# A change to a kernel

A Trainium2 kernel in Tile. Each change is traced through the code before it is run; then its result is given, and at the end why.

## The reference

~~~python
import math
import jax, jax.numpy as jnp
from jax import lax
import numpy as np
D_MODEL = 2048
BATCH = 1
SEQ = 1024
DEPTH = 1
ATT_HEADS = 8
ATT_QK_DIM = 64
ATT_V_DIM = 2 * ATT_QK_DIM
D_ATT = ATT_HEADS * ATT_V_DIM
D_ATT_QK = ATT_HEADS * 2 * ATT_QK_DIM
Q_BLOCK = 128
D_SSM = D_MODEL // 2
SSM_GROUP = 16
SSM_GROUPS = D_SSM // SSM_GROUP
SSM_STATE = 64
DT_MIN = 1e-3
DT_MAX = 1e-1
IN_SIZES = (D_ATT_QK, D_ATT_QK, D_ATT, D_ATT, D_SSM, D_SSM, D_MODEL, D_MODEL)
N_IN = sum(IN_SIZES)
RMS_EPS = 1e-6
kernel_name = "hybrid_diffattn_s5_gated_block"
def rms_norm(x, gain):
    xf = x.astype(jnp.float32)
    y = xf * lax.rsqrt(jnp.mean(xf * xf, axis=-1, keepdims=True) + RMS_EPS)
    return (y * gain.astype(jnp.float32)).astype(x.dtype)
def lambda_init_fn(layer_idx):
    return 0.8 - 0.6 * math.exp(-0.3 * layer_idx)
def diff_attention(q, k, v, lam):
    bsz, seq = q.shape[0], q.shape[1]
    n_blocks = seq // Q_BLOCK
    scale = ATT_QK_DIM ** -0.5
    q_blocks = q.reshape(bsz, n_blocks, Q_BLOCK, ATT_HEADS, 2, ATT_QK_DIM).swapaxes(0, 1)
    k_pos = jnp.arange(seq)
    def one_block(args):
        q_blk, blk = args
        s = jnp.einsum('bqhcd,bkhcd->bhcqk', q_blk, k).astype(jnp.float32) * scale
        q_pos = blk * Q_BLOCK + jnp.arange(Q_BLOCK)
        causal = k_pos[None, :] <= q_pos[:, None]
        s = jnp.where(causal, s, -jnp.inf)
        p = jax.nn.softmax(s, axis=-1)
        w = p[:, :, 0] - lam * p[:, :, 1]
        return jnp.einsum('bhqk,bkhe->bqhe', w.astype(v.dtype), v)
    out = lax.map(one_block, (q_blocks, jnp.arange(n_blocks)))
    return out.swapaxes(0, 1).reshape(bsz, seq, ATT_HEADS, ATT_V_DIM)
def s5_branch(u, lam_re, lam_im, log_dt, b_re, b_im, c_re, c_im, d_skip, w_glu, b_glu):
    f32 = jnp.float32
    bsz, seq, _ = u.shape
    uf = u.astype(f32).reshape(bsz, seq, SSM_GROUPS, SSM_GROUP)
    dt = jnp.exp(log_dt.astype(f32))[:, None]
    lr = lam_re.astype(f32)
    li = lam_im.astype(f32)
    mag = jnp.exp(lr * dt)
    ab_re = mag * jnp.cos(li * dt)
    ab_im = mag * jnp.sin(li * dt)
    nr = ab_re - 1.0
    ni = ab_im
    den = lr * lr + li * li
    coef_re = (nr * lr + ni * li) / den
    coef_im = (ni * lr - nr * li) / den
    br = b_re.astype(f32)
    bi = b_im.astype(f32)
    bb_re = coef_re[..., None] * br - coef_im[..., None] * bi
    bb_im = coef_re[..., None] * bi + coef_im[..., None] * br
    bu_re = jnp.einsum('bsgc,gpc->bsgp', uf, bb_re)
    bu_im = jnp.einsum('bsgc,gpc->bsgp', uf, bb_im)
    a_re = jnp.broadcast_to(ab_re[None, None], (1, seq, SSM_GROUPS, SSM_STATE))
    a_im = jnp.broadcast_to(ab_im[None, None], (1, seq, SSM_GROUPS, SSM_STATE))
    def combine(e1, e2):
        a1r, a1i, b1r, b1i = e1
        a2r, a2i, b2r, b2i = e2
        return (a2r * a1r - a2i * a1i,
                a2r * a1i + a2i * a1r,
                a2r * b1r - a2i * b1i + b2r,
                a2r * b1i + a2i * b1r + b2i)
    _, _, xs_re, xs_im = lax.associative_scan(combine, (a_re, a_im, bu_re, bu_im), axis=1)
    y = (jnp.einsum('bsgp,gcp->bsgc', xs_re, c_re.astype(f32))
         - jnp.einsum('bsgp,gcp->bsgc', xs_im, c_im.astype(f32)))
    y = y.reshape(bsz, seq, D_SSM) + d_skip.astype(f32) * u.astype(f32)
    y = jax.nn.gelu(y.astype(u.dtype))
    return y * jax.nn.sigmoid(y @ w_glu + b_glu)
def setup_inputs(seed: int = 0) -> dict:
    key = jax.random.key(seed)
    ks = jax.random.split(key, 24)
    f32 = jnp.float32
    L = DEPTH
    def nrm(k, shape, std):
        return jax.random.normal(k, shape, f32) * std
    n_idx = jnp.arange(SSM_STATE, dtype=f32)
    lam_re = -0.5 + nrm(ks[10], (L, SSM_GROUPS, SSM_STATE), 0.01)
    lam_im = math.pi * n_idx[None, None, :] + nrm(ks[11], (L, SSM_GROUPS, SSM_STATE), 0.01)
    log_dt = jax.random.uniform(ks[12], (L, SSM_GROUPS), f32,
                                minval=math.log(DT_MIN), maxval=math.log(DT_MAX))
    return {
        "x": jax.random.normal(ks[0], (BATCH, SEQ, D_MODEL), f32),
        "ln_gain": 1.0 + nrm(ks[1], (L, D_MODEL), 0.02),
        "w_in": nrm(ks[2], (L, D_MODEL, N_IN), D_MODEL ** -0.5),
        "q_norm_gain": 1.0 + nrm(ks[3], (L, ATT_QK_DIM), 0.02),
        "k_norm_gain": 1.0 + nrm(ks[4], (L, ATT_QK_DIM), 0.02),
        "lambda_q1": nrm(ks[5], (L, ATT_QK_DIM), 0.1),
        "lambda_k1": nrm(ks[6], (L, ATT_QK_DIM), 0.1),
        "lambda_q2": nrm(ks[7], (L, ATT_QK_DIM), 0.1),
        "lambda_k2": nrm(ks[8], (L, ATT_QK_DIM), 0.1),
        "subln_gain": 1.0 + nrm(ks[9], (L, ATT_V_DIM), 0.02),
        "ssm_lambda_re": lam_re,
        "ssm_lambda_im": lam_im,
        "ssm_log_dt": log_dt,
        "ssm_b_re": nrm(ks[13], (L, SSM_GROUPS, SSM_STATE, SSM_GROUP), (2.0 * SSM_GROUP) ** -0.5),
        "ssm_b_im": nrm(ks[14], (L, SSM_GROUPS, SSM_STATE, SSM_GROUP), (2.0 * SSM_GROUP) ** -0.5),
        "ssm_c_re": nrm(ks[15], (L, SSM_GROUPS, SSM_GROUP, SSM_STATE), (2.0 * SSM_STATE) ** -0.5),
        "ssm_c_im": nrm(ks[16], (L, SSM_GROUPS, SSM_GROUP, SSM_STATE), (2.0 * SSM_STATE) ** -0.5),
        "ssm_d": 1.0 + nrm(ks[17], (L, D_SSM), 0.1),
        "w_glu": nrm(ks[18], (L, D_SSM, D_SSM), D_SSM ** -0.5),
        "b_glu": nrm(ks[19], (L, D_SSM), 0.01),
        "w_proj_att": nrm(ks[20], (L, D_ATT, D_MODEL), D_ATT ** -0.5),
        "w_proj_ssm": nrm(ks[21], (L, D_SSM, D_MODEL), D_SSM ** -0.5),
        "w_out": nrm(ks[22], (L, D_MODEL, D_MODEL), D_MODEL ** -0.5),
    }
def reference(x, ln_gain, w_in, q_norm_gain, k_norm_gain, lambda_q1, lambda_k1, lambda_q2,
              lambda_k2, subln_gain, ssm_lambda_re, ssm_lambda_im, ssm_log_dt, ssm_b_re,
              ssm_b_im, ssm_c_re, ssm_c_im, ssm_d, w_glu, b_glu, w_proj_att, w_proj_ssm, w_out):
    bsz, seq, _ = x.shape
    splits = [int(s) for s in np.cumsum(IN_SIZES)[:-1]]
    for l in range(DEPTH):
        lam_init = lambda_init_fn(l)
        h = rms_norm(x, ln_gain[l])
        proj = h @ w_in[l]
        q, k, v, z_att, u, z_ssm, g_att, g_ssm = jnp.split(proj, splits, axis=-1)
        q = rms_norm(q.reshape(bsz, seq, ATT_HEADS, 2, ATT_QK_DIM), q_norm_gain[l])
        k = rms_norm(k.reshape(bsz, seq, ATT_HEADS, 2, ATT_QK_DIM), k_norm_gain[l])
        v = v.reshape(bsz, seq, ATT_HEADS, ATT_V_DIM)
        lam = (jnp.exp(jnp.sum(lambda_q1[l].astype(jnp.float32) * lambda_k1[l].astype(jnp.float32)))
               - jnp.exp(jnp.sum(lambda_q2[l].astype(jnp.float32) * lambda_k2[l].astype(jnp.float32)))
               + lam_init)
        attn = diff_attention(q, k, v, lam)
        attn = rms_norm(attn, subln_gain[l]) * (1.0 - lam_init)
        y_att = attn.reshape(bsz, seq, D_ATT) * jax.nn.silu(z_att)
        y_ssm = s5_branch(u, ssm_lambda_re[l], ssm_lambda_im[l], ssm_log_dt[l], ssm_b_re[l],
                          ssm_b_im[l], ssm_c_re[l], ssm_c_im[l], ssm_d[l], w_glu[l], b_glu[l])
        y_ssm = y_ssm.astype(x.dtype) * jax.nn.silu(z_ssm)
        merged = (jax.nn.sigmoid(g_att) * (y_att @ w_proj_att[l])
                  + jax.nn.sigmoid(g_ssm) * (y_ssm @ w_proj_ssm[l]))
        x = x + merged @ w_out[l]
    return x
_drawn_inputs = setup_inputs
def setup_inputs(seed=0):
    import zlib
    import numpy as np
    out = dict(_drawn_inputs(seed))
    spreads = {}
    factors = {'ln_gain': 4.846,
     'q_norm_gain': 8.0,
     'k_norm_gain': 8.0,
     'lambda_q1': 200.0,
     'lambda_q2': 3.864,
     'lambda_k2': 5.941,
     'subln_gain': 38.651,
     'ssm_lambda_re': 64.0,
     'ssm_lambda_im': 61.696,
     'ssm_log_dt': 62.12,
     'ssm_b_re': 64.0,
     'ssm_b_im': 64.0,
     'ssm_c_re': 64.0,
     'ssm_c_im': 64.0,
     'ssm_d': 4.386,
     'b_glu': 186.821}
    for name, (base, spread) in spreads.items():
        noise = np.random.default_rng([zlib.crc32(name.encode()), seed]).standard_normal(out[name].shape)
        drawn = base * np.exp(spread * noise) if base else spread * noise
        out[name] = __import__('jax').numpy.asarray(drawn.astype(out[name].dtype))
    for name, factor in factors.items():
        out[name] = (out[name] * factor).astype(out[name].dtype)
    return out
~~~

## The kernel

This version passes the check below. Parts that the changes do not touch are left out, as marked.

~~~python
import math
from contextlib import ExitStack
import concourse.bass as bass
import concourse.tile as tile
from concourse import mybir
from concourse._compat import with_exitstack
from concourse.masks import make_identity
F32 = mybir.dt.float32
F32R = mybir.dt.float32r
I32 = mybir.dt.int32
AF = mybir.ActivationFunctionType
ALU = mybir.AluOpType
AX = mybir.AxisListType
PSUM = bass.MemoryType.PSUM
DRAM = bass.MemoryType.DRAM
P = 128
S = 1024
DM = 2048
H = 8
KT = DM // P
NT = S // P
G = 64
CH = 16
NST = 64
TC = 8
NPAIR = G // 2
NP = 1
WT = 512
EPS = 1e-6
LAM_INIT = 0.8 - 0.6 * math.exp(-0.3 * 0)
NEG = -1.0e30
C_LNG = 0
C_GQ = C_LNG + KT
C_GK = C_GQ + 1
C_SUB = C_GK + 1
C_BGLU = C_SUB + 1
C_LRE = C_BGLU + 8
C_LIM = C_LRE + NPAIR
C_LDT = C_LIM + NPAIR
C_D = C_LDT + NPAIR
N_SMALL = C_D + NPAIR
@with_exitstack
def hybrid_block(ctx: ExitStack, tc: tile.TileContext, x_t, x_n, w_t, w_v, w_glu, w_pa, w_ps,
                 w_out, small, lams, ssm_bc, out, dbg=None):
    nc = tc.nc
    V, A, Q, T, D = nc.vector, nc.scalar, nc.gpsimd, nc.tensor, nc.sync
    def after(ins, other):
        tc.add_manual_dep(ins.ins, other.ins.name,
                          mybir.DependencyInfo(mybir.DependencyClass.Sync, mybir.DependencyReason.DATA),
                          reason="order of loads")
    const = ctx.enter_context(tc.tile_pool(name="const", bufs=1))
    dram = ctx.enter_context(tc.tile_pool(name="dram", bufs=1, space=DRAM))
    wpool = ctx.enter_context(tc.tile_pool(name="wpool", bufs=3))
    def split(hi, lo, src, eng=None):
        A.activation(hi, src, AF.Copy)
        (eng or V).tensor_tensor(lo, src, hi.bitcast(F32), ALU.subtract)
    def load_w(src, n):
        raw = wpool.tile([P, n, WT // n], F32, name="w_raw", tag="w_raw", bufs=2)
        D.dma_start(raw, src)
        hi = wpool.tile([P, n, WT // n], F32R, name="w_hi", tag="w_hi")
        lo = wpool.tile([P, n, WT // n], F32R, name="w_lo", tag="w_lo")
        split(hi, lo, raw)
        return hi, lo
    def newton_rsqrt(pool, y, v, n):
        s = pool.tile(list(v.shape), F32, name=n + "_s", tag=n + "_s", bufs=1)
        yi = y.bitcast(I32)
        V.tensor_scalar(yi, v.bitcast(I32), 1, None, ALU.arith_shift_right)
        V.tensor_scalar(yi, yi, -1.0, float(0x5F3759DF), ALU.mult, ALU.add)
        for _ in range(4):
            V.tensor_tensor(s, y, y, ALU.mult)
            V.tensor_tensor(s, s, v, ALU.mult)
            V.tensor_scalar(s, s, -0.5, 1.5, ALU.mult, ALU.add)
            V.tensor_tensor(y, y, s, ALU.mult)
    def exact_exp(pool, out_, x, n):
        sh = list(x.shape)
        xc = pool.tile(sh, F32, name=n + "xc")
        kf = pool.tile(sh, F32, name=n + "kf")
        r = pool.tile(sh, F32, name=n + "r")
        p = pool.tile(sh, F32, name=n + "p")
        ki = pool.tile(sh, I32, name=n + "ki")
# ... lines 81 to 96 left out
    def exact_sincos(pool, sn, cs, th, n):
        sh = list(th.shape)
        def new(m):
            return pool.tile(sh, F32, name=n + m)
# ... lines 101 to 141 left out
    def cmul(eng, ore, oim, are, aim, bre, bim, t1, t2):
        eng.tensor_tensor(t1, are, bre, ALU.mult)
        eng.tensor_tensor(t2, aim, bim, ALU.mult)
        eng.tensor_tensor(ore, t1, t2, ALU.subtract)
        eng.tensor_tensor(t1, are, bim, ALU.mult)
        eng.tensor_tensor(t2, aim, bre, ALU.mult)
        eng.tensor_tensor(oim, t1, t2, ALU.add)
    sm = const.tile([P, N_SMALL], F32, name="sm")
    ident = const.tile([P, P], F32, name="ident")
    idr = const.tile([P, P], F32R, name="idr")
    maskr = const.tile([P, P], F32R, name="maskr")
    ones2 = const.tile([P, 2], F32, name="ones2")
    blk2 = const.tile([P, 2], F32, name="blk2")
    gqk = const.tile([P, 1], F32, name="gqk")
    sub8 = const.tile([P, 1], F32, name="sub8")
    nlam = const.tile([P, 1], F32, name="nlam")
    rstd = const.tile([P, NT], F32, name="rstd")
    qkss = const.tile([P, 32, NT], F32, name="qkss")
    d_k = dram.tile([H, P, S], F32, name="d_k")
    d_qs = [dram.tile([H, P, S], F32, name=f"d_q{i}") for i in range(2)]
    d_ks = [dram.tile([H, P, S], F32, name=f"d_k{i}") for i in range(2)]
    d_vs = [dram.tile([S, 1024], F32, name=f"d_v{i}") for i in range(2)]
    d_za = dram.tile([H, P, S], F32, name="d_za")
    d_zs = dram.tile([8, P, S], F32, name="d_zs")
    d_ga = dram.tile([KT, P, S], F32, name="d_ga")
    d_gs = dram.tile([KT, P, S], F32, name="d_gs")
    d_yg = dram.tile([8, P, S], F32, name="d_yg")
    d_ys = dram.tile([8, P, S], F32, name="d_ys")
    d_ps = dram.tile([KT, P, S], F32, name="d_ps")
    d_o = dram.tile([H, P, S], F32, name="d_o")
    d_row = dram.tile([1, S], F32, name="d_row")
    d_rk = dram.tile([16, S], F32, name="d_rk")
    d_f = dram.tile([H, S], F32, name="d_f")
    d_kz = dram.tile([NPAIR, 32, 256], F32, name="d_kz")
    D.dma_start(sm, small)
    make_identity(nc, ident)
    V.memset(ones2, 1.0)
    V.memset(blk2, 0.0)
    V.memset(blk2[0:64, 0:1], 1.0)
    V.memset(blk2[64:128, 1:2], 1.0)
    with tc.tile_pool(name="mk", bufs=1) as mk:
        maskt = mk.tile([P, P], F32, name="maskt")
        V.memset(maskt, 0.0)
        Q.affine_select(out=maskt, in_=maskt, compare_op=ALU.is_ge, fill=NEG, base=0,
                        pattern=[[-1, P]], channel_multiplier=1)
        V.tensor_copy(maskr, maskt)
        V.tensor_copy(idr, ident)
    V.tensor_tensor(gqk, sm[:, C_GQ:C_GQ + 1], sm[:, C_GK:C_GK + 1], ALU.mult)
    V.tensor_scalar(gqk, gqk, 0.125, None, ALU.mult)
    V.tensor_scalar(sub8, sm[:, C_SUB:C_SUB + 1], 1.0 - LAM_INIT, None, ALU.mult)
    def act_half(pool, loader):
        ah = [pool.tile([P, 512], F32R, name="ah", tag=f"ah{k}") for k in range(8)]
        al = [pool.tile([P, 512], F32R, name="al", tag=f"al{k}") for k in range(8)]
        for k in range(8):
            loader(k, ah[k], al[k])
        return ah, al
    def proj_half(src, a, ps):
        ah, al = a
        for k in range(8):
            if k % 4 == 0:
                wh, wl = load_w(src[:, k:k + 4], 4)
            for n, (w, b) in enumerate(((wh, ah), (wh, al), (wl, ah))):
                T.matmul(ps, lhsT=w[:, k % 4], rhs=b[k], start=(k == 0 and n == 0), stop=(k == 7 and n == 2))
        return ps
    def glu_half(t, act, psum, tag, ev, tags):
        tk = slice(t * 512, (t + 1) * 512)
        def ld(k, hi, lo):
            r = ev.tile([P, 512], F32, name="r", tag=tags[0])
            D.dma_start(r, d_yg[k, :, tk])
            split(hi, lo, r)
        a = act_half(act, ld)
        for ct in range(8):
            ps = proj_half(w_glu[ct], a, psum.tile([P, 512], F32, name="pg", tag=tag))
            sg = ev.tile([P, 512], F32, name="sg", tag=tags[1])
            A.activation(sg, ps, AF.Sigmoid, bias=sm[:, C_BGLU + ct:C_BGLU + ct + 1])
            r = ev.tile([P, 512], F32, name="r", tag=tags[0])
            D.dma_start(r, d_yg[ct, :, tk])
            z = ev.tile([P, 512], F32, name="z", tag=tags[2])
            D.dma_start(z, d_zs[ct, :, tk])
            Q.tensor_tensor(r, r, sg, ALU.mult)
            Q.tensor_tensor(r, r, z, ALU.mult)
            D.dma_start(d_ys[ct, :, tk], r)
    with ExitStack() as pa_ctx:
        hpool = pa_ctx.enter_context(tc.tile_pool(name="hpool", bufs=1))
        hh = [hpool.tile([P, S], F32R, name=f"hh{k}") for k in range(KT)]
        hl = [hpool.tile([P, S], F32R, name=f"hl{k}") for k in range(KT)]
        rbc = hpool.tile([P, S], F32, name="rbc")
        ssm_ctx = ExitStack()
        par = ssm_ctx.enter_context(tc.tile_pool(name="par", bufs=1, side="right"))
        acc = pa_ctx.enter_context(tc.tile_pool(name="acc", bufs=4, space=PSUM))
        sps = pa_ctx.enter_context(tc.tile_pool(name="sps", bufs=1, space=PSUM))
        first = load_w(w_t[8, :, 0:4], 4)
        pw = par.tile([P, 2, NPAIR, 9], F32, name="pw")
        coef = par.tile([P, 2, NPAIR], F32, name="coef")
        r8 = par.tile([P, NPAIR], F32, name="r8")
        elo = par.tile([P, 2, NPAIR, 16], F32, name="elo")
        ehi = par.tile([P, 2, NPAIR, 8], F32, name="ehi")
        idc = par.tile([32, CH], F32, name="idc")
        bd = par.tile([P, NP, 2, 32], F32, name="bd")
        cbh = par.tile([P, NP, 2, 256], F32R, name="cbh")
        cbl = par.tile([P, NP, 2, 256], F32R, name="cbl")
        sst = par.tile([P, 2, NP, P], F32, name="sst")
        stg = pa_ctx.enter_context(tc.tile_pool(name="stg", bufs=2))
        with tc.tile_pool(name="pro", bufs=1) as pro:
            for k in range(KT):
                xr = pro.tile([P, S], F32, name="xr", tag="xr", bufs=4)
# ... lines 248 to 251 left out
            s2 = pro.tile([P, 2, NT], F32, name="s2")
            ss = pro.tile([P, NT], F32, name="ss")
            for t in range(NT):
                for i in range(2):
                    xn = pro.tile([P, S], F32, name="xn", tag="xr", bufs=4)
# ... lines 257 to 261 left out
            rt = sps.tile([NT, P], F32, name="rt", tag="tr", bufs=2)
            T.transpose(rt, rstd, ident)
            rts = pro.tile([NT, P], F32, name="rts")
# ... lines 265 to 267 left out
        def params():
            with tc.tile_pool(name="pro2", bufs=1, side="right") as pro:
                params_(pro)
        def params_(pro):
            lm = pro.tile([P, 4, 64], F32, name="lm")
            D.dma_start(lm, lams.to_broadcast([P, 4, 64]))
            lp = pro.tile([P, 2, 64], F32, name="lp")
            V.tensor_tensor(lp, lm[:, 0:2], lm[:, 2:4], ALU.mult)
            ls = pro.tile([P, 2], F32, name="ls")
            V.tensor_reduce(ls, lp, AX.X, ALU.add)
            le = pro.tile([P, 2], F32, name="le")
# ... lines 279 to 281 left out
            def new(n):
                return pro.tile([P, NPAIR], F32, name=n)
# ... lines 284 to 296 left out
            pt1 = pro.tile([P, NPAIR, 8], F32, name="pt1")
            pt2 = pro.tile([P, NPAIR, 8], F32, name="pt2")
# ... lines 299 to 348 left out
            zz = pro.tile([P, 1, P], F32, name="zz")
# ... lines 350 to 352 left out
        def proj_t(src, pre=None):
            ps = [acc.tile([P, 512], F32, name="acc", tag="acc") for _ in range(2)]
            for k4 in range(0, KT, 4):
                wh, wl = pre if pre is not None and k4 == 0 else load_w(src[:, k4:k4 + 4], 4)
                for j in range(4):
                    k = k4 + j
                    for n, (w, a) in enumerate(((wh, hh), (wh, hl), (wl, hh))):
                        for t in range(2):
                            T.matmul(ps[t], lhsT=w[:, j], rhs=a[k][:, t * 512:(t + 1) * 512],
                                     start=(k == 0 and n == 0), stop=(k == KT - 1 and n == 2))
            return ps
        def ssm_tile(ct, ut):
            unat = sp.tile([P, 8, TC, CH], F32, name="unat", tag="b1")
            utv = ut.rearrange("p (c j) -> p j c", j=TC)
            for b in range(2):
                tp = sps.tile([P, 4, P], F32, name="tp", tag="tr", bufs=2)
                for j in range(4):
                    T.transpose(tp[:, j], utv[:, TC - 1 - (4 * b + j)], ident)
                A.activation(unat[:, :, 4 * b:4 * b + 4, :].rearrange("p g j c -> p j g c"),
                             tp.rearrange("p j (g c) -> p j g c", c=CH), AF.Copy)
            ynat = sp.tile([P, TC, 8, CH], F32, name="ynat", tag="b2")
            for q in range(4):
                ssm_unit(ct, q, unat, ynat)
            yt = sp.tile([P, P, TC], F32, name="yt", tag="b1")
            for b in range(2):
                tp = sps.tile([P, 4, P], F32, name="tp", tag="tr", bufs=2)
                for j in range(4):
                    T.transpose(tp[:, j], ynat[:, 4 * b + j].rearrange("p g c -> p (g c)"), ident)
                A.activation(yt[:, :, 4 * b:4 * b + 4].rearrange("p c j -> p j c"), tp, AF.Copy)
            D.dma_start(d_yg[ct], yt.rearrange("p c j -> p (c j)"))
        def ssm_unit(ct, q, unat, ynat):
            p0 = ct * 4 + q
            pr = slice(p0, p0 + NP)
            tp = sps.tile([P, 2, P], F32, name="tp", tag="tr", bufs=2)
            for g in range(2):
                T.transpose(tp[:, g], unat[:, 2 * q + g].rearrange("p j c -> p (j c)"), ident)
            uh = sp.tile([P, 2, P], F32R, name="uh")
            ul = sp.tile([P, 2, P], F32R, name="ul")
            split(uh, ul, tp)
            bc = sp.tile([P, NP, 4, CH], F32, name="bc")
            D.dma_start(bc, ssm_bc[:, pr])
            bb = sp.tile([P, 2, NP, CH], F32, name="bb")
            s1 = sp.tile([P, NP, 9, CH], F32, name="s1")
            s2 = sp.tile([P, NP, 9, CH], F32, name="s2")
            cf = [coef[:, i, pr].unsqueeze(2).to_broadcast([P, NP, CH]) for i in range(2)]
            cmul(Q, bb[:, 0], bb[:, 1], bc[:, :, 0], bc[:, :, 1], cf[0], cf[1], s1[:, :, 0], s2[:, :, 0])
            bp = sp.tile([P, 2, NP, TC, CH], F32, name="bp", tag="bp")
# ... lines 400 to 402 left out
            ca = sp.tile([P, 2, NP, 9, CH], F32, name="ca")
# ... lines 404 to 420 left out
            tp = sps.tile([P, NP, 2, 2, 64], F32, name="tp", tag="tr", bufs=2)
# ... lines 422 to 424 left out
            bh = sp.tile([P, 2, P], F32R, name="bh")
            bl = sp.tile([P, 2, P], F32R, name="bl")
            tpf = tp.rearrange("p r g i n -> p (r g) (i n)")
            split(bh, bl, tpf)
            gp = sps.tile([32, NP, P], F32, name="gp", tag="v")
# ... lines 430 to 433 left out
            gs = sp.tile([32, NP, P], F32, name="gs", tag="f1")
# ... lines 435 to 439 left out
            kr = sp.tile([P, 2, P], F32, name="kr", tag="bp")
# ... lines 441 to 444 left out
            kh = sp.tile([P, 2, P], F32R, name="kh")
            kl = sp.tile([P, 2, P], F32R, name="kl")
            split(kh, kl, kr, Q)
            vp = sps.tile([P, NP, 2, P], F32, name="vp", tag="v")
# ... lines 449 to 453 left out
            vs = sp.tile([P, 2, NP, P], F32, name="vs")
# ... lines 455 to 462 left out
            ex = sp.tile([P, 2, NP, 8, 16], F32, name="ex")
            eh = [ehi[:, i, pr].unsqueeze(3).to_broadcast([P, NP, 8, 16]) for i in range(2)]
            el = [elo[:, i, pr].unsqueeze(2).to_broadcast([P, NP, 8, 16]) for i in range(2)]
            e1 = sp.tile([P, NP, 8, 16], F32, name="e1", tag="s1")
            e2 = sp.tile([P, NP, 8, 16], F32, name="e2", tag="s2")
# ... lines 468 to 470 left out
            f1 = sp.tile([P, NP, P], F32, name="f1", tag="f1")
            f2 = sp.tile([P, NP, P], F32, name="f2")
            ro = sp.tile([P, 2, NP, P], F32, name="ro")
# ... lines 474 to 490 left out
            sh = sp.tile([P, 2, NP, P], F32R, name="sh")
            sl = sp.tile([P, 2, NP, P], F32R, name="sl")
            split(sh, sl, sst, Q)
            yp = sps.tile([P, NP, 256], F32, name="yp", tag="y")
            for r in range(NP):
                for i in range(2):
                    for m, (s, c) in enumerate(((sh, cbh), (sh, cbl), (sl, cbh))):
                        T.matmul(yp[:, r], lhsT=s[:, i, r], rhs=c[:, r, i],
                                 start=(i == 0 and m == 0), stop=False, skip_group_check=True)
                for g2 in range(2):
                    g = 2 * r + g2
                    for m, (u, k) in enumerate(((uh, kh), (uh, kl), (ul, kh))):
                        T.matmul(yp[:, r, g2 * P:(g2 + 1) * P], lhsT=u[:, g], rhs=k[:, g],
                                 start=False, stop=(m == 2), skip_group_check=True)
            ypf = yp.rearrange("p r n -> p (r n)")
            w1 = sp.tile([P, 256], F32, name="w1", tag="ro")
# ... lines 507 to 513 left out
        rq = const.tile([P, 32, NT], F32, name="rq")
        nrq = const.tile([P, 16, NT], F32, name="nrq")
        def qk_norms():
            r2 = stg.tile([P, 1, NT], F32, name="r2")
            V.tensor_tensor(r2[:, 0], rstd, rstd, ALU.mult)
            V.tensor_scalar(qkss, qkss, 1.0 / 64, None, ALU.mult)
            V.tensor_tensor(qkss, qkss, r2.to_broadcast([P, 32, NT]), ALU.mult)
            V.tensor_scalar(qkss, qkss, EPS, None, ALU.add)
            newton_rsqrt(stg, rq, qkss, "rq")
            r3 = stg.tile([P, 1, NT], F32, name="r3")
            V.tensor_copy(r3[:, 0], rstd)
            V.tensor_tensor(rq, rq, r3.to_broadcast([P, 32, NT]), ALU.mult)
            rkp = sps.tile([P, P], F32, name="rkp", tag="tr", bufs=2)
            T.transpose(rkp, rq[:, 16:32].rearrange("p a t -> p (a t)"), ident)
            rks = stg.tile([P, P], F32, name="rks", bufs=1)
            V.tensor_copy(rks, rkp)
            D.dma_start(d_rk.rearrange("a (t p) -> (a t) p", p=P), rks)
            V.tensor_scalar(nrq, rq[:, 0:16], -1.0, None, ALU.mult)
        def norms(src, col, t):
            sq = stg.tile([P, 512], F32, name="sq", tag="sq")
            A.activation(sq, src, AF.Square)
            sp_ = sps.tile([P, 4, 2], F32, name="ssq_", tag="tr", bufs=2)
            for j in range(4):
                T.matmul(sp_[:, j], lhsT=sq[:, j * P:(j + 1) * P], rhs=blk2, start=True, stop=True)
            V.tensor_copy(qkss[:, col:col + 2, 4 * t:4 * t + 4], sp_.rearrange("p j c -> p c j"))
        def store2(dst, hi, lo):
            for d_, s_ in zip(dst, (hi, lo)):
                D.dma_start(d_, s_.bitcast(F32))
        def split_tiles():
            return (stg.tile([P, 512], F32R, name="sh_", tag="sh_"),
                    stg.tile([P, 512], F32R, name="sl_", tag="sl_", bufs=1))
        def evac_q(ps, h):
            for t in range(2):
                tk = slice(t * 512, (t + 1) * 512)
                hi, lo = split_tiles()
                A.activation(hi, ps[t], AF.Copy, scale=gqk)
                V.scalar_tensor_tensor(lo, ps[t], gqk, hi.bitcast(F32), ALU.mult, ALU.subtract)
                store2([d[h, :, tk] for d in d_qs], hi, lo)
                norms(ps[t], 2 * h, t)
        def evac_k(ps, h):
            for t in range(2):
                st = stg.tile([P, 512], F32, name="st", tag="st")
                A.activation(st, ps[t], AF.Copy)
                D.dma_start(d_k[h, :, t * 512:(t + 1) * 512], st)
                norms(ps[t], 16 + 2 * h, t)
        def norm_k(h):
            for t in range(2):
                tk = slice(t * 512, (t + 1) * 512)
                st = stg.tile([P, 512], F32, name="st", tag="st")
                D.dma_start(st, d_k[h, :, tk])
                rb = stg.tile([P, 512], F32, name="rb", tag="sq")
                for c in range(2):
                    D.dma_start(rb[64 * c:64 * c + 64], d_rk[2 * h + c:2 * h + c + 1, tk].to_broadcast([64, 512]))
                V.tensor_tensor(st, st, rb, ALU.mult)
                hi, lo = split_tiles()
                split(hi, lo, st)
                store2([d[h, :, tk] for d in d_ks], hi, lo)
        def evac_gate(ps, dst, silu):
            for t in range(2):
                st = stg.tile([P, 512], F32, name="st", tag="st")
                sg = stg.tile([P, 512], F32, name="sg", tag="sq")
                V.tensor_tensor(st, ps[t], rbc[:, t * 512:(t + 1) * 512], ALU.mult)
                A.activation(sg, st, AF.Sigmoid)
                if silu:
                    Q.tensor_tensor(st, st, sg, ALU.mult)
                    D.dma_start(dst[:, t * 512:(t + 1) * 512], st)
                else:
                    D.dma_start(dst[:, t * 512:(t + 1) * 512], sg)
        def do_u(ct):
            ps = proj_t(w_t[ct], None)
            ut = sp.tile([P, S], F32, name="ut", tag="b2")
            for t in range(2):
                V.tensor_tensor(ut[:, t * 512:(t + 1) * 512], ps[t], rbc[:, t * 512:(t + 1) * 512], ALU.mult)
            return ut
        rest = []
        for i in range(8):
            rest += [("q", i), ("k", i)]
        rest += [("nk", 0)]
        for i in range(8):
            rest += [("za", i), ("zs", i), ("ga", 2 * i), ("ga", 2 * i + 1),
                     ("gs", 2 * i), ("gs", 2 * i + 1)]
        def do_rest(todo, pre=None):
            for kind, i in todo:
                if kind == "q":
                    evac_q(proj_t(w_t[8 + i], pre), i)
                    pre = None
                elif kind == "k":
                    evac_k(proj_t(w_t[16 + i]), i)
                elif kind == "nk":
                    qk_norms()
                    for h in range(H):
                        norm_k(h)
                elif kind == "za":
                    evac_gate(proj_t(w_t[24 + i]), d_za[i], True)
                elif kind == "zs":
                    evac_gate(proj_t(w_t[32 + i]), d_zs[i], True)
                elif kind == "ga":
                    evac_gate(proj_t(w_t[40 + i]), d_ga[i], False)
                else:
                    evac_gate(proj_t(w_t[56 + i]), d_gs[i], False)
        def do_v(vst):
            for cb in range(2):
                for th in range(2):
                    ps = [acc.tile([P, 512], F32, name="acc", tag="acc") for _ in range(4)]
                    for k in range(KT):
                        wh, wl = load_w(w_v[cb, :, k:k + 1], 1)
                        for t in range(4):
                            tt = slice((4 * th + t) * P, (4 * th + t + 1) * P)
                            for n, (a, w) in enumerate(((hh, wh), (hh, wl), (hl, wh))):
                                T.matmul(ps[t], lhsT=a[k][:, tt], rhs=w[:, 0],
                                         start=(k == 0 and n == 0), stop=(k == KT - 1 and n == 2))
                    for t in range(4):
                        tt = 4 * th + t
                        hi, lo = (vst.tile([P, 512], F32R, name=n, tag=n) for n in ("vsh", "vsl"))
                        A.activation(hi, ps[t], AF.Copy, scale=rstd[:, tt:tt + 1])
                        V.scalar_tensor_tensor(lo, ps[t], rstd[:, tt:tt + 1], hi.bitcast(F32), ALU.mult, ALU.subtract)
                        store2([d[tt * P:(tt + 1) * P, cb * 512:(cb + 1) * 512] for d in d_vs], hi, lo)
        do_rest(rest[:3], first)
        params()
        sp = ssm_ctx.enter_context(tc.tile_pool(name="sp", bufs=1, side="right"))
        do_rest(rest[3:17])
        rest = rest[17:]
        per = 6
        for ct in range(8):
            ut = do_u(ct)
            ssm_tile(ct, ut)
            do_rest(rest[:per])
            rest = rest[per:]
        ssm_ctx.close()
        with tc.tile_pool(name="vst", bufs=4, side="right") as vst:
            do_v(vst)
        act = ctx.enter_context(tc.tile_pool(name="act", bufs=1, side="right"))
        do_rest(rest)
        glu_half(0, act, acc, "acc", stg, ("st", "sq", "sh_"))
    sums = const.tile([P, H, NT, 2], F32, name="sums")
    ssq = const.tile([P, H, NT], F32, name="ssq")
    ev = ctx.enter_context(tc.tile_pool(name="ev", bufs=2, side="right"))
    with ExitStack() as at:
        kq = at.enter_context(tc.tile_pool(name="kq", bufs=2))
        pp = at.enter_context(tc.tile_pool(name="pp", bufs=2))
        tiny = at.enter_context(tc.tile_pool(name="tiny", bufs=6))
        ssp = at.enter_context(tc.tile_pool(name="ssp", bufs=2, space=PSUM))
        tps = at.enter_context(tc.tile_pool(name="tps", bufs=1, space=PSUM))
        ac2 = at.enter_context(tc.tile_pool(name="ac2", bufs=1, space=PSUM))
        marks = {}
        def head(h):
            def load(dst, src):
                ins = D.dma_start(dst.bitcast(F32), src)
                if h == 1:
                    after(ins, marks["exp0"])
            qs, kh, kl = [], [], []
            for c in range(2):
                rows = slice(64 * c, 64 * c + 64)
                q_, k1, k2 = (kq.tile([P, S], F32R, name=n, tag=f"{n}{c}") for n in ("qs", "kh", "kl"))
                for e in range(2):
                    load(q_[64 * e:64 * e + 64], d_qs[e][h, rows])
                    load(k1[64 * e:64 * e + 64], d_ks[0][h, rows])
                    load(k2[64 * e:64 * e + 64], d_ks[1][h, rows])
                qs.append(q_)
                kh.append(k1)
                kl.append(k2)
            vh, vl = (kq.tile([P, NT, P], F32R, name=n, tag=n) for n in ("vh", "vl"))
            for v_, d_ in zip((vh, vl), d_vs):
                load(v_, d_[:, h * P:(h + 1) * P].rearrange("(t p) c -> p t c", p=P))
            for qb in range(2):
                nk = 4 * qb + 4
                wth = pp.tile([P, nk, 512], F32R, name="wth", tag=f"wth{qb}", bufs=1)
                wtl = pp.tile([P, nk, 512], F32R, name="wtl", tag=f"wtl{qb}", bufs=1)
                for t in range(4):
# ... lines 683 to 685 left out
                    for c in range(2):
                        sps_ = ssp.tile([P, S], F32, name="s", tag="s")
# ... lines 688 to 695 left out
                        mx = tiny.tile([P, 1], F32, name="mx", tag="mx")
                        V.tensor_reduce(mx, sps_[:, 0:w], AX.X, ALU.max)
                        V.tensor_tensor(mx, mx, nrq[:, 2 * h + c, tt:tt + 1], ALU.mult)
                        pe = pp.tile([P, S], F32, name="pe", tag=f"pe{c}")
                        if c == 0:
                            su = tiny.tile([P, 2], F32, name="su", tag="su")
# ... lines 702 to 707 left out
                    rr = tiny.tile([P, 1], F32, name="rr", tag="rr")
                    V.scalar_tensor_tensor(rr, rs[:, 1:2], su[:, 0:1], nlam, ALU.mult, ALU.mult)
                    V.scalar_tensor_tensor(pc[0][:, 0:w], pc[1][:, 0:w], rr, pc[0][:, 0:w], ALU.mult, ALU.add)
                    for j0 in range(0, tt + 1, 4):
                        n = min(4, tt + 1 - j0)
                        tp = tps.tile([P, 4, P], F32, name="tp", tag="tp", bufs=2)
# ... lines 714 to 717 left out
                op = tps.tile([P, 512], F32, name="op", tag="op")
                for j in range(nk):
                    q0 = max(0, j - 4 * qb) * P
                    for m, (v_, w_) in enumerate(((vh, wth), (vh, wtl), (vl, wth))):
                        T.matmul(op[:, q0:], lhsT=v_[:, j], rhs=w_[:, j, q0:],
                                 start=(j == 0 and m == 0), stop=(j == nk - 1 and m == 2),
                                 skip_group_check=True)
                os_ = pp.tile([P, 512], F32, name="os", tag="os")
                A.activation(os_, op, AF.Copy)
                D.dma_start(d_o[h, :, qb * 512:(qb + 1) * 512], os_)
                sq = pp.tile([P, 512], F32, name="osq", tag="osq")
                A.activation(sq, op, AF.Square)
                sm_ = tps.tile([P, 4, 2], F32, name="osm", tag="tp", bufs=2)
                for t in range(4):
                    T.matmul(sm_[:, t], lhsT=sq[:, t * P:(t + 1) * P], rhs=ones2, start=True, stop=True)
                V.tensor_copy(ssq[:, h, 4 * qb:4 * qb + 4], sm_[:, :, 0])
        for h in range(H):
            head(h)
        fr = tiny.tile([P, H, NT], F32, name="fr", tag="fr", bufs=1)
        V.tensor_scalar(ssq, ssq, 1.0 / P, None, ALU.mult)
        V.tensor_tensor(ssq, ssq, sums[:, :, :, 0], ALU.mult)
        V.tensor_tensor(ssq, ssq, sums[:, :, :, 0], ALU.mult)
        V.tensor_scalar(ssq, ssq, EPS, None, ALU.add)
        newton_rsqrt(tiny, fr, ssq, "fr")
        V.tensor_tensor(fr, fr, sums[:, :, :, 0], ALU.mult)
        fp = tps.tile([64, P], F32, name="fp", tag="tp", bufs=2)
        T.transpose(fp, fr.rearrange("p h t -> p (h t)"), ident)
        fs = tiny.tile([64, P], F32, name="fs", tag="fs", bufs=1)
        V.tensor_copy(fs, fp)
        D.dma_start(d_f.rearrange("h (t p) -> (h t) p", p=P), fs)
        glu_half(1, act, ac2, "pc", ev, ("r", "sg", "z"))
        for t in range(2):
            tk = slice(t * 512, (t + 1) * 512)
            def ld(k, hi, lo):
                r = ev.tile([P, 512], F32, name="r", tag="r")
                ins = D.dma_start(r, d_ys[k, :, tk])
                if t == 1 and k == 0:
                    after(ins, marks["exp7"])
                split(hi, lo, r)
            a = act_half(act, ld)
            for ct in range(KT):
                ps = proj_half(w_ps[ct], a, ac2.tile([P, 512], F32, name="pc", tag="pc"))
                z = ev.tile([P, 512], F32, name="z", tag="z")
                D.dma_start(z, d_gs[ct, :, tk])
                V.tensor_tensor(z, z, ps, ALU.mult)
                D.dma_start(d_ps[ct, :, tk], z)
    mg = ctx.enter_context(tc.tile_pool(name="mg", bufs=1))
    po = ctx.enter_context(tc.tile_pool(name="po", bufs=6, space=PSUM))
    ac3 = ctx.enter_context(tc.tile_pool(name="ac3", bufs=2, space=PSUM))
    halves = []
    for t in range(2):
        tk = slice(t * 512, (t + 1) * 512)
        def ld(k, hi, lo):
            r = ev.tile([P, 512], F32, name="r", tag="r")
            D.dma_start(r, d_o[k, :, tk])
            f = ev.tile([P, 512], F32, name="f", tag="sg")
            D.dma_start(f, d_f[k:k + 1, tk].to_broadcast([P, 512]))
            z = ev.tile([P, 512], F32, name="z", tag="z")
            D.dma_start(z, d_za[k, :, tk])
            V.scalar_tensor_tensor(r, r, sub8, f, ALU.mult, ALU.mult)
            V.tensor_tensor(r, r, z, ALU.mult)
            split(hi, lo, r)
        halves.append(act_half(mg if t == 0 else act, ld))
    for t in range(2):
        tk = slice(t * 512, (t + 1) * 512)
        mh, ml = [], []
        for ct in range(KT):
            ps = proj_half(w_pa[ct], halves[t], ac3.tile([P, 512], F32, name="pc", tag="pc"))
            z = ev.tile([P, 512], F32, name="z", tag="z")
            D.dma_start(z, d_ga[ct, :, tk])
            r = ev.tile([P, 512], F32, name="r", tag="r")
            D.dma_start(r, d_ps[ct, :, tk])
            V.tensor_tensor(z, z, ps, ALU.mult)
            V.tensor_tensor(r, r, z, ALU.add)
            mh.append(mg.tile([P, 512], F32R, name="mh", tag=f"mh{ct}"))
            ml.append(mg.tile([P, 512], F32R, name="ml", tag=f"ml{ct}"))
            split(mh[ct], ml[ct], r)
        for cb in range(4):
            ps = [po.tile([P, 512], F32, name="o", tag="o") for _ in range(4)]
            for k in range(KT):
                wh, wl = load_w(w_out[cb, :, k:k + 1], 1)
                for i in range(4):
                    tt = slice(i * P, (i + 1) * P)
                    for n, (a, w) in enumerate(((mh, wh), (mh, wl), (ml, wh))):
                        T.matmul(ps[i], lhsT=a[k][:, tt], rhs=w[:, 0],
                                 start=(k == 0 and n == 0), stop=(k == KT - 1 and n == 2))
            for i in range(4):
                tt = slice((4 * t + i) * P, (4 * t + i + 1) * P)
                r = ev.tile([P, 512], F32, name="r", tag="r")
                D.dma_start(r, x_n[tt, cb * 512:(cb + 1) * 512])
# ... lines 808 to 815 left out
    def rep(a):
        return np.concatenate([a, a], axis=0)
# ... lines 818 to 824 left out
    def tiles(m):
        k, n = m.shape
        return m.reshape(k // P, P, n // P, P).transpose(2, 1, 0, 3)
    def wide(m):
        k, n = m.shape
        return m.reshape(k // P, P, n // 512, 512).transpose(2, 1, 0, 3)
# ... lines 831 to 834 left out
    d["w_ps"] = tiles(f["w_proj_ssm"][0])
    d["w_out"] = wide(f["w_out"][0])
    def pairs(a):
        a = a.reshape((NPAIR, 2, NST) + a.shape[2:])
        a = np.moveaxis(a, 0, 2)
        return a.reshape((P,) + a.shape[2:])
# ... lines 841 to 853 left out
_INS = ["x_t", "x_n", "w_t", "w_v", "w_glu", "w_pa", "w_ps", "w_out", "small", "lams", "ssm_bc"]
def kernel(**inputs):
# ... lines 856 to 861 left out
    for name in _INS:
        a = _np.ascontiguousarray(laid[name])
        arrays[f"in_{name}_dram"] = a
        args.append(nc.dram_tensor(f"in_{name}_dram", a.shape, mybir.dt.from_np(a.dtype), kind="ExternalInput").ap())
    args.append(nc.dram_tensor("out_0_dram", (S, DM), F32, kind="ExternalOutput").ap())
# ... lines 867 to 871 left out
~~~

## The check

Each version is built for the chip and then run in the instruction-level simulator with its race detector on. The run must end, and the outputs must be finite and agree with the reference within bounds. A version can fail by a data race, a semaphore race, a deadlock, NaN or inf, wrong values, a read of memory that it has not written, or a refusal by the build. The simulator fills memory that was never written with NaN and refuses most reads of bytes that still belong to an earlier tile. Tile gives a tile its slot at its first write; tiles of one tag take their slots in the order in which the code first writes them, while other ready work may be reordered; a deadlock over slots is found when the kernel is built. The race detector takes semaphore waits and drains, with what follows from them, as order. Queue order serves between TensorE's matmuls and transposes, except in the row-tile case below; on another engine it does not order a compute instruction's write after an earlier compute instruction's read, whatever the distance. It also counts as data races, when nothing orders them, two engines on one PSUM bank and 32-partition quadrant, reads included; two matmuls from different row tiles of one tiling mode into one bank and quadrant; and two Pool instructions in which different Q7 cores both read or both write the same 16 partitions, the cores being counted from each operand's start partition. A wait on an engine's compute instruction covers its earlier compute instructions. Most reads of SBUF or PSUM bytes last written under another tensor's name are refused, padding included.

## Change 1, to the kernel above

~~~diff
--- before.py
+++ after.py
@@ -151,12 +151,11 @@
     idr = const.tile([P, P], F32R, name="idr")
     maskr = const.tile([P, P], F32R, name="maskr")
     ones2 = const.tile([P, 2], F32, name="ones2")
-    blk2 = const.tile([P, 2], F32, name="blk2")
+    sel = const.tile([P, 160], F32R, name="sel")
     gqk = const.tile([P, 1], F32, name="gqk")
     sub8 = const.tile([P, 1], F32, name="sub8")
     nlam = const.tile([P, 1], F32, name="nlam")
     rstd = const.tile([P, NT], F32, name="rstd")
-    qkss = const.tile([P, 32, NT], F32, name="qkss")
     d_k = dram.tile([H, P, S], F32, name="d_k")
     d_qs = [dram.tile([H, P, S], F32, name=f"d_q{i}") for i in range(2)]
     d_ks = [dram.tile([H, P, S], F32, name=f"d_k{i}") for i in range(2)]
@@ -176,9 +175,9 @@
     D.dma_start(sm, small)
     make_identity(nc, ident)
     V.memset(ones2, 1.0)
-    V.memset(blk2, 0.0)
-    V.memset(blk2[0:64, 0:1], 1.0)
-    V.memset(blk2[64:128, 1:2], 1.0)
+    V.memset(sel.bitcast(F32), 0.0)
+    V.memset(sel[0:64, 32:33].bitcast(F32), 1.0)
+    V.memset(sel[64:128, 33:34].bitcast(F32), 1.0)
     with tc.tile_pool(name="mk", bufs=1) as mk:
         maskt = mk.tile([P, P], F32, name="maskt")
         V.memset(maskt, 0.0)
@@ -218,8 +217,8 @@
             D.dma_start(r, d_yg[ct, :, tk])
             z = ev.tile([P, 512], F32, name="z", tag=tags[2])
             D.dma_start(z, d_zs[ct, :, tk])
-            Q.tensor_tensor(r, r, sg, ALU.mult)
-            Q.tensor_tensor(r, r, z, ALU.mult)
+            V.tensor_tensor(r, r, sg, ALU.mult)
+            V.tensor_tensor(r, r, z, ALU.mult)
             D.dma_start(d_ys[ct, :, tk], r)
     with ExitStack() as pa_ctx:
         hpool = pa_ctx.enter_context(tc.tile_pool(name="hpool", bufs=1))
@@ -511,31 +510,33 @@
             V.tensor_tensor(ynat[:, :, 2 * q:2 * q + 2, :].rearrange("p j g c -> p g j c"),
                             w1.rearrange("p (g j c) -> p g j c", g=2, c=CH),
                             yp.rearrange("p r (g j c) -> p (r g) j c", g=2, c=CH), ALU.mult)
-        rq = const.tile([P, 32, NT], F32, name="rq")
+        rq = const.tile([P, 16, NT], F32, name="rq")
         nrq = const.tile([P, 16, NT], F32, name="nrq")
+        nps = [sps.tile([P, 512], F32, name=f"nps{t}", tag=("v", "y")[t]) for t in range(2)]
         def qk_norms():
-            r2 = stg.tile([P, 1, NT], F32, name="r2")
-            V.tensor_tensor(r2[:, 0], rstd, rstd, ALU.mult)
-            V.tensor_scalar(qkss, qkss, 1.0 / 64, None, ALU.mult)
-            V.tensor_tensor(qkss, qkss, r2.to_broadcast([P, 32, NT]), ALU.mult)
-            V.tensor_scalar(qkss, qkss, EPS, None, ALU.add)
-            newton_rsqrt(stg, rq, qkss, "rq")
-            r3 = stg.tile([P, 1, NT], F32, name="r3")
-            V.tensor_copy(r3[:, 0], rstd)
-            V.tensor_tensor(rq, rq, r3.to_broadcast([P, 32, NT]), ALU.mult)
-            rkp = sps.tile([P, P], F32, name="rkp", tag="tr", bufs=2)
-            T.transpose(rkp, rq[:, 16:32].rearrange("p a t -> p (a t)"), ident)
-            rks = stg.tile([P, P], F32, name="rks", bufs=1)
-            V.tensor_copy(rks, rkp)
-            D.dma_start(d_rk.rearrange("a (t p) -> (a t) p", p=P), rks)
-            V.tensor_scalar(nrq, rq[:, 0:16], -1.0, None, ALU.mult)
-        def norms(src, col, t):
+            for t in range(2):
+                rb = rbc[0:32, t * 512:(t + 1) * 512]
+                v = stg.tile([32, 512], F32, name="nv", tag="st")
+                y = stg.tile([32, 512], F32, name="ny", tag="sq")
+                V.scalar_tensor_tensor(v, nps[t][0:32], 1.0 / 64, rb, ALU.mult, ALU.mult)
+                V.tensor_tensor(v, v, rb, ALU.mult)
+                V.tensor_scalar(v, v, EPS, None, ALU.add)
+                newton_rsqrt(stg, y, v, "nr")
+                V.tensor_tensor(y, y, rb, ALU.mult)
+                D.dma_start(d_rk[:, t * 512:(t + 1) * 512], y[16:32])
+                tp = sps.tile([P, 4, 32], F32, name="rqp", tag="tr", bufs=2)
+                for j in range(4):
+                    T.transpose(tp[:, j], y[:, j * P:(j + 1) * P], ident[0:32, 0:32])
+                V.tensor_copy(rq[:, :, 4 * t:4 * t + 4].rearrange("p a t -> p t a"), tp[:, :, 0:16])
+            V.tensor_scalar(nrq, rq, -1.0, None, ALU.mult)
+        def norms(src, row, t):
             sq = stg.tile([P, 512], F32, name="sq", tag="sq")
             A.activation(sq, src, AF.Square)
-            sp_ = sps.tile([P, 4, 2], F32, name="ssq_", tag="tr", bufs=2)
-            for j in range(4):
-                T.matmul(sp_[:, j], lhsT=sq[:, j * P:(j + 1) * P], rhs=blk2, start=True, stop=True)
-            V.tensor_copy(qkss[:, col:col + 2, 4 * t:4 * t + 4], sp_.rearrange("p j c -> p c j"))
+            hi, lo = split_tiles()
+            split(hi, lo, sq)
+            for n, m in enumerate((hi, lo)):
+                T.matmul(nps[t], lhsT=sel[:, 32 - row:160 - row], rhs=m,
+                         start=(row == 0 and n == 0), stop=(row == 30 and n == 1), skip_group_check=True)
         def store2(dst, hi, lo):
             for d_, s_ in zip(dst, (hi, lo)):
                 D.dma_start(d_, s_.bitcast(F32))
@@ -633,7 +634,7 @@
         sp = ssm_ctx.enter_context(tc.tile_pool(name="sp", bufs=1, side="right"))
         do_rest(rest[3:17])
         rest = rest[17:]
-        per = 6
+        per = 5
         for ct in range(8):
             ut = do_u(ct)
             ssm_tile(ct, ut)
@@ -643,11 +644,25 @@
         with tc.tile_pool(name="vst", bufs=4, side="right") as vst:
             do_v(vst)
         act = ctx.enter_context(tc.tile_pool(name="act", bufs=1, side="right"))
+        glu_half(0, act, acc, "acc", stg, ("st", "sq", "sh_"))
         do_rest(rest)
-        glu_half(0, act, acc, "acc", stg, ("st", "sq", "sh_"))
+        glu_half(1, act, acc, "acc", stg, ("st", "sq", "sh_"))
     sums = const.tile([P, H, NT, 2], F32, name="sums")
     ssq = const.tile([P, H, NT], F32, name="ssq")
     ev = ctx.enter_context(tc.tile_pool(name="ev", bufs=2, side="right"))
+    def ps_half(t, psum):
+        tk = slice(t * 512, (t + 1) * 512)
+        def ld(k, hi, lo):
+            r = ev.tile([P, 512], F32, name="r", tag="r")
+            D.dma_start(r, d_ys[k, :, tk])
+            split(hi, lo, r)
+        a = act_half(act, ld)
+        for ct in range(KT):
+            ps = proj_half(w_ps[ct], a, psum.tile([P, 512], F32, name="pc", tag="pc"))
+            z = ev.tile([P, 512], F32, name="z", tag="z")
+            D.dma_start(z, d_gs[ct, :, tk])
+            V.tensor_tensor(z, z, ps, ALU.mult)
+            D.dma_start(d_ps[ct, :, tk], z)
     with ExitStack() as at:
         kq = at.enter_context(tc.tile_pool(name="kq", bufs=2))
         pp = at.enter_context(tc.tile_pool(name="pp", bufs=2))
@@ -745,39 +760,27 @@
         fs = tiny.tile([64, P], F32, name="fs", tag="fs", bufs=1)
         V.tensor_copy(fs, fp)
         D.dma_start(d_f.rearrange("h (t p) -> (h t) p", p=P), fs)
-        glu_half(1, act, ac2, "pc", ev, ("r", "sg", "z"))
-        for t in range(2):
-            tk = slice(t * 512, (t + 1) * 512)
-            def ld(k, hi, lo):
-                r = ev.tile([P, 512], F32, name="r", tag="r")
-                ins = D.dma_start(r, d_ys[k, :, tk])
-                if t == 1 and k == 0:
-                    after(ins, marks["exp7"])
-                split(hi, lo, r)
-            a = act_half(act, ld)
-            for ct in range(KT):
-                ps = proj_half(w_ps[ct], a, ac2.tile([P, 512], F32, name="pc", tag="pc"))
-                z = ev.tile([P, 512], F32, name="z", tag="z")
-                D.dma_start(z, d_gs[ct, :, tk])
-                V.tensor_tensor(z, z, ps, ALU.mult)
-                D.dma_start(d_ps[ct, :, tk], z)
+        ps_half(0, ac2)
     mg = ctx.enter_context(tc.tile_pool(name="mg", bufs=1))
     po = ctx.enter_context(tc.tile_pool(name="po", bufs=6, space=PSUM))
     ac3 = ctx.enter_context(tc.tile_pool(name="ac3", bufs=2, space=PSUM))
-    halves = []
-    for t in range(2):
+    prp = ctx.enter_context(tc.tile_pool(name="prp", bufs=3))
+    def pa_inputs(t, pool):
         tk = slice(t * 512, (t + 1) * 512)
         def ld(k, hi, lo):
-            r = ev.tile([P, 512], F32, name="r", tag="r")
+            r = prp.tile([P, 512], F32, name="pr", tag="pr")
             D.dma_start(r, d_o[k, :, tk])
-            f = ev.tile([P, 512], F32, name="f", tag="sg")
+            z = prp.tile([P, 512], F32, name="pz", tag="pz")
+            D.dma_start(z, d_za[k, :, tk])
+            f = prp.tile([P, 512], F32, name="pf", tag="pf")
             D.dma_start(f, d_f[k:k + 1, tk].to_broadcast([P, 512]))
-            z = ev.tile([P, 512], F32, name="z", tag="z")
-            D.dma_start(z, d_za[k, :, tk])
             V.scalar_tensor_tensor(r, r, sub8, f, ALU.mult, ALU.mult)
             V.tensor_tensor(r, r, z, ALU.mult)
             split(hi, lo, r)
-        halves.append(act_half(mg if t == 0 else act, ld))
+        return act_half(pool, ld)
+    halves = [pa_inputs(0, mg)]
+    ps_half(1, ac3)
+    halves.append(pa_inputs(1, act))
     for t in range(2):
         tk = slice(t * 512, (t + 1) * 512)
         mh, ml = [], []
~~~

### Trace

1. The hunks, in order.
   - Constants: `blk2` becomes `sel` [128,160] F32R; `qkss` is dropped. `sel` is zeroed, with ones in columns 32 and 33.
   - `glu_half`: its two multiplies move from `Q` to `V`.
   - `rq` shrinks to [P,16,NT]. `nps[0]` and `nps[1]` take the PSUM tags "v" and "y" of `sps`. `qk_norms` works on 32 rows. `norms` accumulates into `nps`, using `split_tiles`.
   - `per` goes from 6 to 5. `glu_half(0)` moves ahead of the last `do_rest(rest)`, and `glu_half(1)` follows it in the first phase.
   - `ps_half` is new (pools `ev`, `act`, tag "pc"). Half 0 runs in `ac2`, half 1 in `ac3`; the `marks["exp7"]` dependency goes.
   - `pa_inputs` uses a new pool `prp` (tags pr, pz, pf, 3 buffers).

2. Does `sel[:, 32 - row:160 - row]` select the right rows? Row 0 takes columns 32:160, so the ones are at slice columns 0 and 1. Row 16 takes 16:144, with ones at 16 and 17. Row 30 takes 2:130, with ones at 30 and 31. Each slice has 128 columns and stays inside 160. Partitions 0-63 feed output `row` and 64-127 feed `row + 1`, which are the two components. The three memsets write the whole tile through a same-size `bitcast` before any matmul. The indices hold.

3. Is the accumulation into `nps[t]` opened and closed once? `rest` begins q0, k0, q1, k1, ..., q7, k7. `norms` gets row 0 from q0 and row 30 from k7, so `start` falls on the first matmul and `stop` on the last. The Trainium skill's PSUM page says that a first matmul clears the bits of its whole bank in the quadrants written, and later ones add where the bit is set. Each matmul writes all 128 partitions and 512 columns, so every later one adds; unselected rows receive zero. Each `nps[t]` fills a 2 KiB bank alone. No other start enters it in the printed lines.

4. Could tags "v" and "y" deadlock? `sps` has `bufs=1`. The first writes of `nps` come in `do_rest(rest[:3])` and the last reads are in `qk_norms`, item 16, inside `rest[3:17]`. `gp`, `vp` and `yp` are first written in `ssm_unit`, called after that. `params_` runs between the two, with left-out lines; its printed tiles are all in SBUF, and no tag can be assumed for the rest. Printed lines show no cycle. Banks: `acc` 4, "tr" 2, "v" 1, "y" 1, eight in all.

5. `qk_norms` shapes and operands. `scalar_tensor_tensor(v, nps[t][0:32], 1.0 / 64, rb, ...)` has one PSUM input, which is legal on VectorE. The result is sum/64 times rstd squared plus EPS, then a reciprocal root times rstd, as before. Transposes take `y[:, j*P:(j+1)*P]` [32,128] to [128,32]; all four have row tile 0. The copy pairs [P,4,16] with [P,4,16], so `rq[p,a,4t+j]` holds row a, token 512t+128j+p. `d_rk` gets rows 16-31, which are k. `nrq` follows. No index is off.

6. `split_tiles` in `norms`: "sl_" has one slot. In `evac_q` the first `lo` goes to its store, then `norms` writes a second. The second waits for that DMA, which depends on nothing later. This closes without a cycle. Space: `nr_s` adds 2 KiB while `qkss`, half of `rq`, `rq_s` and `rks` go, so growth is nil or small.

7. Does each DRAM tile read by the moved `glu_half(0)` already have its writer? It reads `D.dma_start(z, d_zs[ct, :, tk])` for ct 0 to 7. The writer is `("zs", i)`, through `evac_gate(..., d_zs[i], True)`, in `do_rest`. After `rest = rest[17:]` there remain 48 items, six per i: za, zs, ga, ga, gs, gs. With `per = 5` the loop consumes 5 × 8 = 40:
   - ct = 0 takes za0, zs0, ga0, ga1, gs0;
   - ct = 4 takes items 20-24: ga6, ga7, gs6, gs7, za4;
   - ct = 7 takes items 35-39: gs11, za6, zs6, ga12, ga13.

   Items 40-47 stay: gs12, gs13, za7, zs7, ga14, ga15, gs14, gs15. Item 43, zs7, is thus run by `do_rest(rest)`.

8. Which comes first? The new lines are `glu_half(0, act, acc, "acc", stg, ...)`, then `do_rest(rest)`, then `glu_half(1, ...)`. In `glu_half(0)` the trip ct = 7 loads `d_zs[7, :, 0:512]`, and no earlier line writes those bytes: `d_zs` is a DRAM pool tile written only at `d_zs[i]`, and i = 7 has not been traced. Tile derives dependencies from the access history, so the read gets no edge from the later write; instead the later write becomes a write after that read. The bytes are unwritten on every schedule. With 6 per trip all 48 items ran inside the loop, so the fault comes from `per = 5` joined with the swap.

9. What follows? If the load is let through, `z` then holds the unwritten fill, NaN in this simulator. `V.tensor_tensor(r, r, z, ALU.mult)` would carry it into `d_ys[7, :, 0:512]`, and from there `ps_half(0, ...)` would contract k = 7 into every `d_ps` tile of the half. So even if the load itself is let through, the output cannot be finite. `glu_half(1)` comes after zs7, and its reads are written. `d_yg` is complete: all eight `ssm_tile` calls precede.

10. The remaining places. `d_gs` is read in `ps_half`, after `do_rest(rest)`, so gs12-gs15 exist. `d_za[7]` and `d_ga` are likewise read later. `ps_half(1, ac3)` uses tag "pc" of `ac3` with 2 banks, plus `po` 6, eight in all. `pa_inputs(1, act)` reuses the `act` slots after the last matmul of `ps_half(1)`; `halves[0]` lives in `mg`. `prp` adds 3 × 3 × 2 KiB = 18 KiB after the attention pools have closed, beside 96 KiB of `mg`, 32 KiB of `act`, 16 KiB of `wpool` and about 12 KiB of `ev`; that is far under 208 KiB. The removed `marks` dependency only ordered loads.

11. Forecast: the norm rewrite and the late-phase pools hold as far as printed. The certain fault is the load of `d_zs[7, :, 0:512]` in `glu_half(0)` before anything has written it. NaN would be its consequence downstream, so the read of never-written memory ranks first.

Verdict before the run: it reads memory that it has not written, or goes out of bounds (chance of passing: 3 in 100).

### Result

The version produced NaN or inf.

~~~text
NonfiniteError: d_zs_81 has 65536 nan elements, 100%
~~~

## Trying a fix

Step 8 found this fault. The 65536 NaN elements of `d_zs_81` are the 128 by 512 values of `d_zs[7, :, 0:512]`. A repair must write zs7 before `glu_half(0)`; running the four leftovers through zs7 first keeps `per = 5` and leaves four between the halves.

~~~diff
--- before.py
+++ after.py
@@ -645,6 +645,7 @@
             do_v(vst)
         act = ctx.enter_context(tc.tile_pool(name="act", bufs=1, side="right"))
+        do_rest(rest[:4])
         glu_half(0, act, acc, "acc", stg, ("st", "sq", "sh_"))
-        do_rest(rest)
+        do_rest(rest[4:])
         glu_half(1, act, acc, "acc", stg, ("st", "sq", "sh_"))
     sums = const.tile([P, H, NT, 2], F32, name="sums")
~~~

The leftovers gs12, gs13, za7 and zs7 now precede `glu_half(0)`, so its last load waits for the store of `d_zs[7]`; ga14, ga15, gs14 and gs15 are not read by either half. No tile, tag or pool is added, so space and bank counts stand. The remaining risk is a second fault in the later phase, in `ps_half`, `prp` or the order of pools, which the failed run may not have reached. A pass is likely. Chance of passing: 88 in 100.

The patched version passed the check.

The run confirms the order: with `do_rest(rest[:4])` first, zs7 is stored before `glu_half(0)`, and the patched version, not run on a chip, ends with values in bounds. The patch cures the fault. It gives up part of the change: four leftover items stand between the two halves instead of eight. Queuing the zs items earlier in `rest` would be another place to mend, and would let eight items stay there, without zs7 among them.

## Why change 1 failed

The deciding rule comes from the code: a DRAM tile holds only what an earlier line stored there, and Tile cannot order a load after a store that the code writes later. In the kernel before, `per = 6` emptied the list inside the loop, and `glu_half(0)` stood after `do_rest(rest)` besides.

A chip would be harmed (not run): NaN is the simulator's fill, but the code there still multiplies by bytes the kernel never stored.

The trace in hindsight. The forecast named the right fault, but the verdict's class did not match: the run reported NaN or inf, not a read of unwritten memory. Steps 7 and 8 hold and decide the case.

Step 11 places the NaN only downstream and so ranks the read of never-written memory first as the report. That is wrong: the message reports NaN in `d_zs_81`, the source of the load itself.

Step 4 rested on left-out lines of `params_`, and step 10's "only ordered loads" on `marks` in left-out lines. Step 10's "about 12 KiB of `ev`" is not supported by the printed lines: tags "r" and "z" give 2 × 2 × 2 = 8 KiB, and left-out lines may add more.

The patched version keeps the norm rewrite and the new pools, so its pass settles the doubts of steps 2 to 6 and 10 for the simulator.

To carry over. When a change puts a consumer ahead of the flush of a work list, or alters how many items are taken before the consumer, list by index the items still queued there and check that none of them writes values that the consumer needs.
